# A change to a kernel

A Trainium2 kernel in Tile. Each change is traced through the code before it is run; then its result is given, and at the end why.

## The inputs

From the reference program:

~~~python
D_MODEL = 1024
BATCH = 1
SEQ = 512
DEPTH = 1
CTX_LEN = 256
GRID_W = 64
N_HEADS = 8
HEAD_DIM = 64
D_ATT = N_HEADS * HEAD_DIM
WIN_ROWS_MAX = 8
WIN_COLS = 16
D_CONV = 512
CONV_WIDTH = 31
N_GROUPS = 4
EXPERTS_PER_GROUP = 8
N_EXPERTS = N_GROUPS * EXPERTS_PER_GROUP
TOP_K_IN_GROUP = 2
D_EXPERT = 512
MOE_BLOCK = 128
NORM_EPS = 1e-6
NEG_INF = -1e30
Q0 = 0
K0 = Q0 + D_ATT
V0 = K0 + D_ATT
GLU0 = V0 + D_ATT
GA0 = GLU0 + 2 * D_CONV
GB0 = GA0 + D_MODEL
D_IN = GB0 + D_MODEL
CHUNK = 64
Q_BLOCK = 2 * CHUNK
N_FOX_HEADS = 8
N_SB_HEADS = 8
FOX_WIDTH = N_FOX_HEADS * HEAD_DIM
SB_WIDTH = N_SB_HEADS * HEAD_DIM
MIX_WIDTH = FOX_WIDTH + SB_WIDTH
IN_COLS = 3 * FOX_WIDTH + N_FOX_HEADS + 3 * SB_WIDTH
PEER_HEADS = 8
PEER_N_KEYS = 128
PEER_N_EXPERTS = PEER_N_KEYS * PEER_N_KEYS
PEER_TOPK = 16
PEER_D_KEY = 256
PEER_HALF = PEER_D_KEY // 2
PEER_TOKEN_BLOCK = 128
N_MOD = 6
EPS = 1e-6
_drawn_inputs = setup_inputs
def setup_inputs(seed=0):
    out = dict(first_inputs(seed))
    for name, value in second_inputs(seed + 1).items():
        if name != "x":
            out[name + "_2"] = value
    return out
def setup_inputs(seed=0):
    import zlib
    import numpy as np
    out = dict(_drawn_inputs(seed))
    spreads = {}
    factors = {'b_mod': 3.417,
     'norm_mix': 6.575,
     'rpb': 8.0,
     'conv_b': 7.935,
     'conv_ln_g': 7.16,
     'conv_ln_b': 8.0,
     'norm_ffn': 3.116,
     'b_router_group': 6.872,
     'b_router_expert': 8.0}
    for name, (base, spread) in spreads.items():
        noise = np.random.default_rng([zlib.crc32(name.encode()), seed]).standard_normal(out[name].shape)
        drawn = base * np.exp(spread * noise) if base else spread * noise
        out[name] = __import__('jax').numpy.asarray(drawn.astype(out[name].dtype))
    for name, factor in factors.items():
        out[name] = (out[name] * factor).astype(out[name].dtype)
    return out
~~~

## The kernel

This version passes the check below. Parts that the changes do not touch are left out, as marked.

~~~python
import itertools
from contextlib import ExitStack
import numpy as np
import concourse.bass as bass
import concourse.tile as tile
from concourse import mybir
from concourse.bass import ds
F32 = mybir.dt.float32
F32R = mybir.dt.float32r
BF = mybir.dt.bfloat16
I32 = mybir.dt.int32
U32 = mybir.dt.uint32
AF = mybir.ActivationFunctionType
OP = mybir.AluOpType
# ... lines 15 to 25 left out
SPILL = 102
# ... lines 27 to 217 left out
class Kern:
# ... lines 219 to 252 left out
        V = self.nc.vector
# ... lines 254 to 261 left out
        V.tensor_tensor(out=t, in0=r, in1=r, op=OP.mult)
        V.tensor_tensor(out=t, in0=t, in1=y, op=OP.mult)
        V.scalar_tensor_tensor(r, t, 1.5, r, op0=OP.add, op1=OP.mult)
# ... lines 265 to 477 left out
        V = self.nc.vector
# ... lines 479 to 507 left out
        V = nc.vector
# ... lines 509 to 538 left out
    def project1(self, hcp, extra, ps, sm, x, h, qT, kT, v):
# ... lines 540 to 601 left out
        for m in range(4):
            self.modulated(sm, cx, bcc, 2, self.amulc, self.mod1[:, 0:8, 1], *hc, ks=((0, 1, 2, 3, 4), (5,), (6,), (7,))[m])
            nc.scalar.mul(qT[:, m], pts[m], 0.125)
# ... lines 605 to 630 left out
        V = self.nc.vector
# ... lines 632 to 676 left out
        V = nc.vector
# ... lines 678 to 786 left out
    def layernorm(self, cv, ps, sm, y):
        nc = self.nc
        V = nc.vector
# ... lines 790 to 798 left out
        nc.scalar.mul(mu, ss[:, :, 0], 1.0 / 512)
# ... lines 800 to 824 left out
        V = nc.vector
# ... lines 826 to 975 left out
    def route(self, mp, rp, ps, hf, turn, slots0, slot, over, gate, blk):
        nc = self.nc
        V = nc.vector
# ... lines 979 to 995 left out
        V.tensor_tensor(out=g[:, :, 0:4], in0=lg[:, :, 0:4], in1=b[:, 0:4].unsqueeze(1).to_broadcast([128, 4, 4]),
                        op=OP.add)
        e = t([128, 4, 4, 8], "e")
        V.tensor_tensor(out=e.rearrange("p j g e -> p j (g e)"), in0=lg[:, :, 4:36],
                        in1=b[:, 4:36].unsqueeze(1).to_broadcast([128, 4, 32]), op=OP.add)
# ... lines 1001 to 1006 left out
        gf = t([128, 4], "gf")
        V.tensor_copy(gf, gi[:, :, 0])
        oh = t([128, 4, 4], "oh")
        iota = self.c("iota")
        V.tensor_tensor(out=oh, in0=iota[:, 0:4].unsqueeze(1).to_broadcast([128, 4, 4]),
                        in1=gf.unsqueeze(2).to_broadcast([128, 4, 4]), op=OP.is_equal)
        V.tensor_tensor(out=e, in0=e, in1=oh.unsqueeze(3).to_broadcast([128, 4, 4, 8]), op=OP.mult)
        es = t([128, 4, 8], "es")
        V.tensor_reduce(out=es, in_=e.rearrange("p j g e -> p j e g"), axis=AX.X, op=OP.add)
# ... lines 1016 to 1023 left out
        V.scalar_tensor_tensor(ek, gf.unsqueeze(1).to_broadcast([128, 2, 4]), 8.0, ek, op0=OP.mult, op1=OP.add)
        ohk = t([128, 2, 4, 32], "ohk")
        V.tensor_tensor(out=ohk, in0=iota[:, 0:32].unsqueeze(1).unsqueeze(1).to_broadcast([128, 2, 4, 32]),
                        in1=ek.unsqueeze(3).to_broadcast([128, 2, 4, 32]), op=OP.is_equal)
        M = t([128, 4, 32], "M", BF)
        V.tensor_tensor(out=M, in0=ohk[:, 0], in1=ohk[:, 1], op=OP.add)
# ... lines 1030 to 1035 left out
        V.tensor_tensor(out=ex, in0=g[:, :, 0:4], in1=gm[:, :, 0:1].to_broadcast([128, 4, 4]), op=OP.subtract)
        d = t([128, 4], "d")
        V.tensor_tensor(out=d, in0=em[:, :, 1], in1=em[:, :, 0], op=OP.subtract)
# ... lines 1039 to 1044 left out
        V.tensor_tensor(out=tmp, in0=rk[:, 0:4].unsqueeze(1).to_broadcast([128, 2, 4, 32]), in1=ohk, op=OP.mult)
        V.tensor_reduce(out=rank, in_=tmp, axis=AX.X, op=OP.add)
# ... lines 1047 to 1050 left out
        V.tensor_scalar(hi, rank, float(CAP), 8192.0, op0=OP.is_ge, op1=OP.mult)
        V.scalar_tensor_tensor(s0, ek, float(CAP), rank, op0=OP.mult, op1=OP.add)
        V.tensor_tensor(out=s0, in0=s0, in1=hi, op=OP.add)
# ... lines 1054 to 1056 left out
        V.tensor_tensor(out=gt, in0=cnt.unsqueeze(2).to_broadcast([128, 32, n]),
                        in1=iota[:, 1:n + 1].unsqueeze(1).to_broadcast([128, 32, n]), op=OP.is_gt)
        nb = t([128, 32], "nb")
        V.tensor_reduce(out=nb, in_=gt, axis=AX.X, op=OP.add)
        pg = t([128, 4], "pg")
        V.tensor_reduce(out=pg, in_=ex, axis=AX.X, op=OP.add)
        end = t([128, 32], "end")
        V.tensor_tensor_scan(out=end, data0=self.c("ones")[:, 0:32], data1=nb, initial=0.0, op0=OP.mult, op1=OP.add)
# ... lines 1065 to 1067 left out
        V.tensor_tensor(out=be, in0=end.unsqueeze(1).to_broadcast([128, 16, 32]),
                        in1=iota[:, 0:16].unsqueeze(2).to_broadcast([128, 16, 32]), op=OP.is_le)
        beg = t([128, 32], "beg")
        V.tensor_tensor(out=beg, in0=end, in1=nb, op=OP.subtract)
        bf = t([128, 17], "bf")
        V.tensor_reduce(out=bf[:, 1:17], in_=be, axis=AX.X, op=OP.add)
        V.tensor_tensor(out=tmp, in0=ohk, in1=beg.unsqueeze(1).unsqueeze(1).to_broadcast([128, 2, 4, 32]), op=OP.mult)
        V.tensor_scalar(bf[:, 1:17], bf[:, 1:17], 31.0, None, op0=OP.min)
        V.tensor_scalar(bf[:, 0:1], end[:, 31:32], -1.0, 0.0, op0=OP.add, op1=OP.max)
        V.tensor_reduce(out=over, in_=tmp, axis=AX.X, op=OP.add)
        V.tensor_copy(blk, bf[0:1, :])
        V.reciprocal(gate[:, 0], gate[:, 0])
        V.scalar_tensor_tensor(over, over, float(CAP), rank, op0=OP.mult, op1=OP.add)
        V.tensor_scalar(hi, hi, -8192.0 - CAP, None, op0=OP.add)
        V.tensor_tensor(out=gate[:, 0], in0=gate[:, 0], in1=pg, op=OP.mult)
        V.tensor_tensor(out=over, in0=over, in1=hi, op=OP.add)
        V.tensor_tensor(out=gate[:, 1], in0=gate[:, 0], in1=d, op=OP.mult)
# ... lines 1085 to 1120 left out
        V = self.nc.vector
# ... lines 1122 to 1126 left out
        V.tensor_tensor(out=gs[:, 2:3], in0=gs[:, 0:1], in1=gs[:, 1:2], op=OP.add)
# ... lines 1128 to 1130 left out
    def swiglu(self, wk, G, U, n=512):
        nc = self.nc
        sg = wk.tile([128, 512], F32, name="sg", tag="sg", bufs=self.two)
        nc.scalar.activation(sg[:, :n], G[:, :n], AF.Silu)
# ... lines 1135 to 1225 left out
        V = nc.vector
# ... lines 1227 to 1290 left out
        V = self.nc.vector
# ... lines 1292 to 1295 left out
        V.tensor_tensor(out=og[:, :, 1], in0=g, in1=g, op=OP.mult)
# ... lines 1297 to 1311 left out
    def do_att2(self):
        nc, tc = self.nc, self.tc
        x = self.xT
        V = nc.vector
# ... lines 1316 to 1318 left out
        V.tensor_tensor(out=self.amul, in0=self.amul, in1=self.p("final_norm"), op=OP.mult)
        with ExitStack() as es:
# ... lines 1321 to 1329 left out
            with ExitStack() as e2:
# ... lines 1331 to 1333 left out
                with tc.tile_pool(name="ps4", bufs=1, space=PSUM) as ps:
# ... lines 1335 to 1343 left out
                    for m in range(8):
                        def out(pt):
                            if m < 4:
                                nc.scalar.mul(fq[:, m], pt, 0.125)
                            else:
                                nc.scalar.copy(fk[:, m - 4], pt)
                        if m == 0:
                            for _ in itertools.zip_longest(*(
                                    self.dmaj_steps(("in2", 0), h, ps,
                                                    lambda pt, m=m: nc.scalar.mul(fq[:, m], pt, 0.125), pump=m == 0)
# ... lines 1354 to 1372 left out
        V = nc.vector
# ... lines 1374 to 1389 left out
        V.scalar_tensor_tensor(z, z, 0.0, e, op0=OP.max, op1=OP.add)
        F = sm.tile([8, T], F32, name="F")
        V.tensor_tensor_scan(out=F, data0=self.c("ones")[:8, 0:1].to_broadcast([8, T]), data1=z, initial=0.0,
                             op0=OP.mult, op1=OP.add)
# ... lines 1394 to 1401 left out
        V = nc.vector
# ... lines 1403 to 1419 left out
        V.scalar_tensor_tensor(out, fo, g, st, op0=OP.mult, op1=OP.mult)
        yield
    def fox(self, fx, ps, sm, h, fq, fk, fv, Fb, sq, sk):
        nc = self.nc
        V = nc.vector
        negu = fx.tile([128, 128], BF, name="negu")
        V.tensor_copy(negu, self.c("negu"))
        def proj(m):
            if m < 4:
                return self.dmaj_steps(("in2", 6 + m // 2), h, ps, lambda pt: nc.scalar.mul(sq[:, m], pt, 0.125))
# ... lines 1430 to 1432 left out
        def scores(hp, i):
            n = 128 * (i + 1)
            S = [ps.tile([128, T], F32, name=f"S{s}", tag=f"S{s}") for s in range(2)]
# ... lines 1436 to 1490 left out
        V = nc.vector
# ... lines 1492 to 1620 left out
    def peer_plan(self):
# ... lines 1622 to 1630 left out
        while c < SPILL:
# ... lines 1632 to 1634 left out
        seq.append(("d", SPILL))
        for c in range(SPILL, 128):
# ... lines 1637 to 1639 left out
        for c in range(SPILL):
            seq.append(("u", c))
        return seq
    def do_peer(self):
        nc, tc, ap = self.nc, self.tc, self.ap
        x = self.xT
        V = nc.vector
# ... lines 1647 to 1650 left out
        with ExitStack() as es:
# ... lines 1652 to 1654 left out
            sd = dp.tile([SPILL, 128, ND], F32, name="sd")
            pp = es.enter_context(tc.tile_pool(name="pp", bufs=1))
# ... lines 1657 to 1661 left out
            S = pp.tile([128, 128], F32, name="S")
# ... lines 1663 to 1684 left out
            with ExitStack() as e2:
                rt = e2.enter_context(tc.tile_pool(name="rt2", bufs=1))
                i1, i2, gt = [rt.tile([128, 4, 128], F32, name=n) for n in ("i1", "i2", "gt")]
                with ExitStack() as e3:
# ... lines 1689 to 1705 left out
                    def x_store(i):
                        r = sm.tile([128, 4, 128], F32, name="xr", tag="sc", bufs=6)
# ... lines 1708 to 1714 left out
                    R = Route(self, sm, i1, i2, gt, lambda h: G.head(h, i1[:, JG], i2[:, JG]))
# ... lines 1716 to 1740 left out
                    while True:
# ... lines 1742 to 1744 left out
                        if s[0] == "d":
                            if G.ready:
# ... lines 1747 to 1750 left out
                            G.tick()
# ... lines 1752 to 1754 left out
                        if m == 0:
# ... lines 1756 to 1763 left out
                            G = Gather(self, pp, rows, ht, idx, gate, S)
# ... lines 1765 to 1767 left out
                            pend.append(query(m, self.dmaj(("wq", m // 2), (hH, hL), ps)))
                            if m == 2:
                                turn()
                        R.run(4.8)
                        G.tick()
                        if G.ready:
                            self.sp.low = "v"
                    R.run(1e9)
                    V.tensor_copy(gate, gt[:, JG])
                    for j in range(3):
                        t1 = ps.tile([128, 4, 128], F32, name="t1", tag="s4", bufs=2)
                        for i, a in enumerate((i1, i2, gt)):
                            nc.tensor.transpose(t1[:, i], a[:, j], self.c("ident"))
                        for i in range(3):
                            nc.scalar.copy(cl[i][:, j * 128:(j + 1) * 128], t1[:, i])
            self.sp.ahead = 2
            self.sp.use(es.enter_context(tc.tile_pool(name="w4", bufs=1)))
            with ExitStack() as e3:
                gp = e3.enter_context(tc.tile_pool(name="gb", bufs=1))
                ps = e3.enter_context(tc.tile_pool(name="ps9", bufs=1, space=PSUM))
                first = []
                while seq[0][0] != "sums":
                    first.append(seq.pop(0)[1])
                seq.pop(0)
                iota = self.c("iota")[:, :128]
                nf = len(first)
                steps = itertools.chain.from_iterable(spill_steps(c, ps, gp) for c in first)
                done, wait = 0, 0.0
                def spent(us):
                    nonlocal wait
                    wait += us
                    if wait > 0:
                        G.tick()
                        wait -= 4.0
                def more():
                    nonlocal done
                    next(steps, None)
                    done += 1
                def onehots(tok):
                    o2 = gp.tile([128, 4, 128], F32, name="o2", tag="o2", bufs=2)
                    V.tensor_tensor(out=o2, in0=iota.unsqueeze(1).to_broadcast([128, 4, 128]),
                                    in1=cl[1][:, tok:tok + 4].unsqueeze(2).to_broadcast([128, 4, 128]),
                                    op=OP.is_equal)
                    o1 = gp.tile([128, 4, 128], F32, name="o1", tag="o1", bufs=2)
                    for t in range(tok, tok + 4):
                        V.tensor_scalar(o1[:, t - tok], iota, cl[0][:, t:t + 1], cl[2][:, t:t + 1],
                                        op0=OP.is_equal, op1=OP.mult)
                    return o2, o1
                hots = [onehots(0)]
                put = []
                for j in range(6):
                    stg = gp.tile([128, 128, 64], F32, name="stg", tag="stg", bufs=2)
                    for b in range(16):
                        n = 16 * j + b
                        if n < 95:
                            hots.append(onehots(4 * n + 4))
                        o2, o1 = hots.pop(0)
                        pg = ps.tile([128, 4, 128], F32, name="pg", tag="pg", bufs=2)
                        for t in range(4):
                            nc.tensor.matmul(pg[:, t], o2[:, t], o1[:, t], start=True, stop=True)
                        nc.scalar.copy(stg[:, :, 4 * b:4 * b + 4], pg.rearrange("p t i -> p i t"))
                        spent(0.85)
                        if put:
                            put.pop(0)()
                        while done < (nf - KEEP) * 8 * (n + 1) // 96:
                            more()
                            spent(0.48)
                    put = [(lambda q=q, j=j, stg=stg: nc.sync.dma_start(out=gd[j, :, q - 16:q], in_=stg[:, q - 16:q]))
                           for q in range(128, 0, -16)]
                for f in put:
                    f()
                    for _ in range(KEEP):
                        more()
                for _ in steps:
                    pass
            with ExitStack() as e3:
                gq = e3.enter_context(tc.tile_pool(name="gq", bufs=1))
                gp = e3.enter_context(tc.tile_pool(name="pe2", bufs=1))
                e4 = e3.enter_context(ExitStack())
                ps = e4.enter_context(tc.tile_pool(name="ps10", bufs=1, space=PSUM))
                acc = [ps.tile([128, 512], F32, name=f"acc{i}", tag=f"acc{i}") for i in range(6)]
                order = [s[1] for s in seq if s[0] == "u"]
                pace = 0.0
                gpace = (259 - G.n) / (252 - SPILL) + 0.02
                G = G.up()
                xr = gp.tile([128, 4, D], F32, name="xr")
                g2, gf = [gp.tile([128, D], F32, name=n) for n in ("g2", "gf")]
                ss = gp.tile([128, 4, 6], F32, name="ss")
                def result(j, hf, src, tmp, add):
                    o = slice(hf * 512, (hf + 1) * 512)
                    V.tensor_tensor(out=tmp[:, 0, o], in0=src, in1=g2[:, o], op=OP.mult)
                    add.tensor_tensor(out=xr[:, j, o], in0=tmp[:, 0, o], in1=xr[:, j, o], op=OP.add)
                    return lambda: nc.scalar.activation(tmp[:, 1, o], xr[:, j, o], AF.Square,
                                                        accum_out=ss[:, j, hf:hf + 1])
                def root(j):
                    b, r, y = [ss[:, j, i:i + 1] for i in range(2, 5)]
                    nc.gpsimd.tensor_scalar(b, ss[:, j, 0:1], 1.0 / D, EPS, op0=OP.mult, op1=OP.add)
                    nc.scalar.activation(r, ss[:, j, 1:2], AF.Ln, scale=1.0 / D, bias=b)
                    nc.scalar.activation(r, r, AF.Exp, scale=-0.5)
                    nc.gpsimd.tensor_scalar(y, ss[:, j, 1:2], 1.0 / D, None, op0=OP.mult)
                    nc.gpsimd.tensor_tensor(out=y, in0=y, in1=b, op=OP.add)
                    nc.gpsimd.tensor_scalar(y, y, -0.5, None, op0=OP.mult)
                def store(j, hfs=(0, 1)):
                    r, y, t = [ss[:, j, i:i + 1] for i in range(3, 6)]
                    if hfs[0] == 0:
                        V.scalar_tensor_tensor(t, r, y, r, op0=OP.mult, op1=OP.mult)
                        V.scalar_tensor_tensor(r, t, 1.5, r, op0=OP.add, op1=OP.mult)
                    for hf in hfs:
                        o = slice(hf * 512, (hf + 1) * 512)
                        V.scalar_tensor_tensor(xr[:, j, o], xr[:, j, o], r, gf[:, o], op0=OP.mult, op1=OP.mult)
                        nc.sync.dma_start(out=ap["out"][j, :, o], in_=xr[:, j, o])
                def fetch(c):
                    g = gp.tile([128, 6, 2, 64], F32, name="gG", tag="gG", bufs=3)
                    nc.sync.dma_start(out=g, in_=gd[:, :, c:c + 2].rearrange("j p c t -> p j c t"))
                    for i in range(2):
                        s = None
                        if c < SPILL:
                            s = gp.tile([128, ND], F32, name="gS2", tag="gS2", bufs=5)
                            nc.sync.dma_start(out=s, in_=sd[c + i])
                        pre[c + i] = (g[:, :, i], s)
                pre = {}
                fetch(order[0])
                def prep(n):
                    c = order[n]
                    if n % 2 == 0 and n + 2 < len(order):
                        fetch(order[n + 2])
                    g, s_c = pre.pop(c)
                    if c >= SPILL:
                        s_c = score(c, ps, gq)
                    A = gp.tile([128, ND], F32, name="A", tag="A", bufs=2)
                    V.tensor_tensor(out=A.rearrange("p (j t) -> p j t", j=6),
                                    in0=s_c.rearrange("p (j t) -> p j t", j=6), in1=g, op=OP.mult)
                    AH = gp.tile([128, ND], F32R, name="AH", tag="AH", bufs=2)
                    AL = gp.tile([128, ND], F32R, name="AL", tag="AL", bufs=2)
                    nc.scalar.copy(AH, A)
                    return A, AH, AL
                def low(A, AH, AL):
                    V.tensor_tensor(out=AL, in0=A, in1=AH, op=OP.subtract)
                    return AH, AL
                nxt = low(*prep(0))
                last, end = [], []
                for n, c in enumerate(order):
                    AH, AL = nxt
                    if n + 1 < len(order):
                        nxt = prep(n + 1)
                    pace += gpace * (2.0 if c >= SPILL else 1.0)
                    while pace > 0:
                        if next(G, True) and not end:
                            assert c < SPILL
                            nc.scalar.preload_act_table_set("natural_log_exp_and_others")
                            t = self.xp.tile([128, 4, D], F32, name="tmp", tag="xT")
                            end = [lambda hf=hf: result(3, hf, ht[:, hf * 512:(hf + 1) * 512], t[:, 0:2], nc.gpsimd)
                                   for hf in range(2)] + [lambda: root(3)] + [lambda hf=hf: store(3, (hf,)) for hf in range(2)]
                        pace -= 1
                    if n + 1 < len(order):
                        nxt = low(*nxt)
                    if end:
                        f = end.pop(0)()
                        end = [f] * callable(f) + end or [lambda: None] * 128
                    H, L = self.sp.get(("u", c // 2), n < 126)
                    last.append((AH, AL, H, L))
                    if n == 126:
                        continue
                    if n == 64:
                        for hf in range(2):
                            pt = ps.tile([128, T], F32, name="pS", tag="pS", bufs=2)
                            for k in range(4):
                                g = self.mod2[:, 40 + 4 * hf + k:41 + 4 * hf + k]
                                nc.tensor.matmul(pt[:, k * 128:(k + 1) * 128], g.to_broadcast([128, 128]),
                                                 self.c("ident"), start=k == 0, stop=k == 3, skip_group_check=True)
                            nc.scalar.copy(g2[:, hf * 512:(hf + 1) * 512], pt)
                    for j in {104: (3,), 117: (0, 1), 118: (2,)}.get(n, ()):
                        nc.sync.dma_start(out=xr[:, j], in_=xs[j])
                    if n == 120:
                        nc.sync.dma_start(out=gf, in_=ap["gfin"])
                    for j in range(3):
                        o = slice(j * 128, (j + 1) * 128)
                        for hfs in ((0,), (1,)) if n == 127 and j else ((0, 1),):
                            for AH, AL, H, L in last:
                                for hf in hfs:
                                    w = slice(hf * 512, (hf + 1) * 512)
                                    self.mm3(acc[2 * j + hf], (AH[:, o], AL[:, o]), (H[:, 0, w], L[:, 0, w]),
                                             n == 0, n == 127 and AH is last[-1][0])
                            if n == 127:
                                if (j, hfs) == (2, (0,)):
                                    store(0)
                                for hf in hfs:
                                    result(j, hf, acc[2 * j + hf], t[:, j % 2 * 2:][:, :2],
                                           nc.gpsimd if j == 1 else V)()
                        if n == 127:
                            root(j)
                    last = []
                store(1)
                store(2)
class Gather:
    def __init__(self, kern, pool, rows, ht, idx, gate, S):
        self.k, self.rows, self.ht, self.idx, self.gate, self.S = kern, rows, ht, idx, gate, S
        self.ready = 0
        self.R = rows.shape[1]
        self.n = 0
    def fetch(self, src, p):
        k = self.k
        k.nc.gpsimd.indirect_dma_start(out=self.rows[:, p % self.R], out_offset=None, in_=k.ap[src],
                                       in_offset=bass.IndirectOffsetOnAxis(ap=self.idx[:, p:p + 1], axis=0))
    def head(self, h, i1, i2):
        o = slice(16 * h, 16 * h + 16)
        self.k.nc.vector.scalar_tensor_tensor(self.idx[:, o], i1[:, o], 128.0, i2[:, o], op0=OP.mult, op1=OP.add)
        self.ready += 16
    def tick(self):
        nc, n, R = self.k.nc, self.n, self.R
        if n < self.ready:
            self.fetch("e_dn", n)
        elif n < 128 or n >= 131:
            return False
        self.n += 1
        if 2 <= n < 130:
            u = self.rows[:, (n - 2) % R]
            nc.gpsimd.tensor_tensor(out=u, in0=u, in1=self.ht, op=OP.mult)
        if 3 <= n:
            u = self.rows[:, (n - 3) % R]
            nc.scalar.activation(u, u, AF.Copy, accum_out=self.S[:, n - 3:n - 2])
        return True
    def act(self):
        nc = self.k.nc
        nc.scalar.activation(self.S, self.S, AF.Gelu)
        nc.vector.tensor_tensor(out=self.S, in0=self.S, in1=self.gate, op=OP.mult)
    def up(self):
        V = self.k.nc.vector
        while self.tick():
            yield
        self.act()
        for p in range(self.R - 1):
            self.fetch("e_up", p)
        for p in range(128):
            if p + self.R - 1 < 128:
                self.fetch("e_up", p + self.R - 1)
            u = self.rows[:, p % self.R]
            if p == 0:
                V.tensor_scalar(self.ht, u, self.S[:, 0:1], None, op0=OP.mult)
            else:
                V.scalar_tensor_tensor(self.ht, u, self.S[:, p:p + 1], self.ht, op0=OP.mult, op1=OP.add)
            yield
class Route:
    def __init__(self, kern, pool, i1, i2, gt, done):
        self.k, self.pool, self.done = kern, pool, done
        self.i = (i1, i2)
        self.gt = gt
        self.tv = pool.tile([128, 4, 8, 16], F32, name="tv")
        self.steps = []
        self.credit = 0.0
        self.halves = -1
    def t(self, shape, name, dt=F32, bufs=1):
        return self.pool.tile(shape, dt, name=name, tag=name, bufs=bufs)
    def add(self, us, f, *a):
        self.steps.append((us, f, a))
    def run(self, us):
        self.credit = min(self.credit, 0.0) + us
        while self.steps and self.credit > 0:
            c, f, a = self.steps.pop(0)
            if c is not None:
                self.credit -= c
                f(*a)
            else:
                self.halves = f
    def need(self, m):
        while self.halves < m:
            assert self.steps
            c, f, a = self.steps.pop(0)
            if c is None:
                self.halves = f
            else:
                self.credit -= c
                f(*a)
    def top16(self, v, i, src, tmp):
        V = self.k.nc.vector
        V.max(out=v[:, 0:8], in_=src)
        V.match_replace(out=tmp, in_to_replace=v[:, 0:8], in_values=src, imm_value=-3e38)
        V.max_index(out=i[:, 0:8], in_max=v[:, 0:8], in_values=src)
        V.max(out=v[:, 8:16], in_=tmp)
        V.max_index(out=i[:, 8:16], in_max=v[:, 8:16], in_values=tmp)
# ... lines 2048 to 2065 left out
        V = self.k.nc.vector
# ... lines 2067 to 2069 left out
        V.tensor_tensor(out=self.cand, in0=self.hv[:, :, 0].unsqueeze(3).to_broadcast([128, 4, 16, 16]),
                        in1=self.hv[:, :, 1].unsqueeze(2).to_broadcast([128, 4, 16, 16]), op=OP.add)
# ... lines 2072 to 2076 left out
        V = self.k.nc.vector
# ... lines 2078 to 2080 left out
        V.tensor_scalar(pu, self.tp, arg, None, op0=op)
# ... lines 2082 to 2084 left out
        V.tensor_tensor(out=oh, in0=iota, in1=pf.unsqueeze(3).to_broadcast([128, 4, 16, 16]), op=OP.is_equal)
        V.tensor_tensor(out=oh, in0=oh, in1=self.hif[:, :, b].unsqueeze(2).to_broadcast([128, 4, 16, 16]), op=OP.mult)
        V.tensor_reduce(out=self.i[b][:, :, 16 * h:16 * h + 16], in_=oh, axis=AX.X, op=OP.add)
# ... lines 2088 to 2091 left out
        V = nc.vector
        g = self.gt.rearrange("p j (h k) -> p (j h) k", h=8)
        tv = self.tv.rearrange("p j h k -> p (j h) k")
        V.tensor_tensor(out=g, in0=tv, in1=tv[:, :, 0:1].to_broadcast([128, 32, 16]), op=OP.subtract)
        nc.scalar.activation(self.gt, self.gt, AF.Exp)
        s = self.t([128, 32], "gsum")
        V.tensor_reduce(out=s, in_=g, axis=AX.X, op=OP.add)
        V.reciprocal(s, s)
        V.tensor_tensor(out=g, in0=g, in1=s.unsqueeze(2).to_broadcast([128, 32, 16]), op=OP.mult)
# ... lines 2101 to 2187 left out
~~~

## The check

Each version is built for the chip and then run in the instruction-level simulator with its race detector on. The run must end, and the outputs must be finite and agree with the reference within bounds. A version can fail by a data race, a semaphore race, a deadlock, NaN or inf, wrong values, a read of memory that it has not written, or a refusal by the build. The simulator fills memory that was never written with NaN and refuses most reads of bytes that still belong to an earlier tile. Tile gives a tile its slot at its first write; tiles of one tag take their slots in the order in which the code first writes them, while other ready work may be reordered; a deadlock over slots is found when the kernel is built. The race detector takes semaphore waits and drains, with what follows from them, as order. Queue order serves between TensorE's matmuls and transposes, except in the row-tile case below; on another engine it does not order a compute instruction's write after an earlier compute instruction's read, whatever the distance. It also counts as data races, when nothing orders them, two engines on one PSUM bank and 32-partition quadrant, reads included; two matmuls from different row tiles of one tiling mode into one bank and quadrant; and two Pool instructions in which different Q7 cores both read or both write the same 16 partitions, the cores being counted from each operand's start partition. A wait on an engine's compute instruction covers its earlier compute instructions. Most reads of SBUF or PSUM bytes last written under another tensor's name are refused, padding included.

## Change 1, to the kernel above

~~~diff
--- before.py
+++ after.py
@@ -1848,7 +1848,7 @@
                 acc = [ps.tile([128, 512], F32, name=f"acc{i}", tag=f"acc{i}") for i in range(6)]
                 order = [s[1] for s in seq if s[0] == "u"]
                 pace = 0.0
-                gpace = (259 - G.n) / (252 - SPILL) + 0.02
+                gpace = (259 - G.n) / (254 - SPILL) + 0.02
                 G = G.up()
                 xr = gp.tile([128, 4, D], F32, name="xr")
                 g2, gf = [gp.tile([128, D], F32, name=n) for n in ("g2", "gf")]
~~~

### Trace

1. Hunk 1, the only one: the divisor in `gpace = (259 - G.n) / (252 - SPILL) + 0.02` becomes `254 - SPILL`, so 150 becomes 152 with `SPILL = 102`. It alters how many `next(G, True)` calls each trip makes. It touches the trip on which `end` is filled, the tile `t` (tag "xT"), and the position of `result(3, …)`, `root(3)`, `store(3, …)` against the loads of `xr[:, 3]`, `g2` and `gf`. No shape, bank or pool changes.

2. Yields of `G.up()`. `tick` returns True until `n >= 131`, giving 131 − G.n yields, provided `ready` has reached 128. The `for p in range(128)` loop gives 128 more. The total is N = 259 − G.n, which matches the constant. A bare `yield` gives None, so `next(G, True)` is truthy only on call N+1.

3. Trip weights. `order` holds c = 102..127 first (26 trips, weight 2, if the omitted lines 1637 to 1639 append one "u" entry per c), then c = 0..101 (102 trips, weight 1). That makes 128 trips, agreeing with `n == 127`. The cumulative weight after trip n ≥ 25 is W(n) = 52 + (n − 25) = n + 27, and W(127) = 154.

4. Calls made. `while pace > 0: … pace -= 1` leaves pace in (−1, 0], so the calls after trip n number ceil(gpace·W). Exhaustion needs gpace·W > N.
Old: W·(N/150 + 0.02) > N gives W > 150N/(N + 3).
New: W > 152N/(N + 3.04).
G.n depends on omitted lines and on `spent`, but lies in 0..131, so N lies in 128..259.

5. Both ends of the range.
N = 128: old 19200/131 = 146.6, W = 147, n = 120. New 19456/131.04 = 148.5, W = 149, n = 122.
N = 200: old 147.8, n = 121. New 30400/203.04 = 149.7, W = 150, n = 123.
N = 259: old 148.3, n = 122. New 39368/262.04 = 150.2, W = 151, n = 124.
The trigger n0 moves about two trips later. The threshold passes 149 when 3N > 452.96, so N ≥ 151, and passes 150 when 2N > 456, so N ≥ 229.

6. Length of the `end` queue. It starts with five entries, and one is popped per trip, starting on n0 itself because `if end:` follows the pace loop. `result` returns a lambda, which `end = [f] * callable(f) + end` puts back at the front. The sequence is: n0 result(3,0); n0+1 Square hf 0; n0+2 result(3,1); n0+3 Square hf 1; n0+4 `root(3)`; n0+5 `store(3,(0,))`; n0+6 `store(3,(1,))`. The pop lies above `if n == 126: continue`, so trips 126 and 127 both pop. Seven pops need n0 + 6 ≤ 127, so n0 ≤ 121.

7. Does the old code fit, and what does that say of N? Old n0 ≤ 121 means W ≤ 148, so 150N/(N+3) < 148, 2N < 444, N < 222. The passing version stores both halves of token block 3 only through these entries, so N lies in 128..221.

8. New code over that range. For N in 128..150, n0 = 122: pops on 122..127 are six, ending with `store(3,(0,))`, and `store(3,(1,))` is never traced. For N in 151..221, n0 = 123: five pops, ending with `root(3)`, and neither half is stored. Is there a drain after the loop? The lines following it are `store(1)` and `store(2)`, and `store(0)` sits inside at `(j, hfs) == (2, (0,))`. Nothing empties `end`. So `ap["out"][3, :, 512:1024]` is unwritten for every admissible N, and possibly all of `out[3]`.

9. Can the build stop earlier? `assert c < SPILL` at n0 = 122 or 123 sees c = n − 26 = 96 or 97, below 102. `t` is bound on n0, before its use in `result(j, hf, acc[…], t[:, j % 2 * 2:][:, :2], …)` at n = 127. Neither raises.

10. Reads of unwritten bytes. `xr[:, 3]` loads at n = 104, `g2` is written at n = 64 and `gf` at n = 120, all ahead of n0. `root(3)` reads `ss[:, 3, 0:2]`, written by the two Squares on earlier pops. With n0 = 122 the last Square into `t[:, 1]` is traced at 125; with n0 = 123 at 126. Both precede `result(0, …)` on `t[:, 0:2]` at 127, and these are tile accesses that Tile orders by its own semaphores. `ht` receives its last update at p = 127, before exhaustion.

11. Weighing. No refusal, race or unwritten on-chip read was found. The certain fault, fixed at trace time on every schedule, is the dropped store for block 3. No printed instruction reads `out`, so the run should end. The unwritten region holds the simulator's NaN fill, which fails the finiteness test before any comparison of values. The less likely alternative is that the gap is reported as wrong values. The forecast is NaN in the output.

Verdict before the run: it produces NaN or inf (chance of passing: 3 in 100).

### Result

The version produced NaN or inf.

~~~text
output 0 (1, 512, 1024): relative error nan (under 2e-2 is asked for); farthest at (0, 384, 512): nan for -1.375953197479248; 65536 of 524288 elements are not finite
~~~

## Trying a fix

Step 8 found it. The 65536 elements are 128 rows × 512 columns, and (0, 384, 512) opens `store(3, (1,))`, so six pops ran and n0 = 122. A repair can empty `end` after the loop, which keeps the new divisor and does not depend on the exact trip.

~~~diff
--- before.py
+++ after.py
@@ -1958,4 +1958,7 @@
                             root(j)
                     last = []
+                while end:
+                    f = end.pop(0)()
+                    end = [f] * callable(f) + end
                 store(1)
                 store(2)
~~~

The one entry left after trip 127, `store(3, (1,))`, is now traced. Its inputs are `xr[:, 3]`, `gf` and the root finished by `store(3, (0,))`, all written earlier, and Tile orders the vector write before the DMA. No tile, bank or pool is added. The loop ends because each `result` returns one lambda and that lambda returns nothing callable. The remaining risk is a second fault that the missing half hid, which seems small. Chance of passing: 95 in 100.

The patched version passed the check.

The run confirms that the missing half of block 3 was the only fault the check sees; the patched version was not run on a chip. The patch cures it and keeps the divisor `254 - SPILL`. It gives up the place of `store(3, (1,))` inside the trips: that store is now traced after the last matmuls, just ahead of `store(1)`. A second pop on a late trip would be another place to mend.

## Why change 1 failed

The rule comes from the code: `end` is popped once per trip, each `result` puts its Square back, and nothing after the loop drained it. The five entries need seven pops, so `end` had to fill by n = 121. Before the change, the divisor `252 - SPILL` kept that for the N of this kernel: with N from 128 to 150, `end` filled at n = 120 or 121.

A chip would be harmed too (not run): the program lacks that store, so those outputs would keep whatever the buffer held.

The trace in hindsight. The forecast was right. Step 8 decided it, resting on the seven pops of step 6 and the bound on N of step 7. The result settles the two cases of step 8: one half of block 3 is missing, so N is at most 150, and not "all of `out[3]`". It also settles step 11's doubt: the gap is reported as non-finite. Three steps rested on left-out lines: step 2 on `ready` having reached 128, step 3 on one "u" entry per c, and step 4 on G.n, which was bounded and not known. The count in the message is consistent with all three. One clause of step 2 is false: `next(G, True)` is truthy on call N+1 and on every later call. That changes nothing, since `and not end` guards the filling, and `end` is never left empty once it is filled.

To carry over. When a pacing constant moves the trip on which a queue of deferred work is filled, count the pops the queue needs, re-queued entries included, against the trips left. Then check whether anything drains the queue after the loop.
